# A change to a kernel

A Trainium2 kernel in Tile. Each change is traced through the code before it is run; then its result is given, and at the end why.

## The inputs

From the reference program:

~~~python
D_MODEL = 1024
BATCH = 1
SEQ = 2048
DEPTH = 2
GRID_W = 64
NA_HEADS = 8
NA_HEAD_DIM = 64
NA_WIN_ROWS = 8
NA_WIN_COLS = 16
NA_QBLOCK = 16
NA_KBLOCK = NA_QBLOCK + NA_WIN_COLS
WIDTH_A = NA_HEADS * NA_HEAD_DIM
GLA_HEADS = 4
GLA_DK = 64
GLA_DV = 128
GLA_RANK = 16
GLA_GATE_NORM = 16.0
WIDTH_B = GLA_HEADS * GLA_DV
HGRN_HEADS = 4
HGRN_DIM = 128
WIDTH_C = HGRN_HEADS * HGRN_DIM
SSD_HEADS = 8
SSD_HEAD_DIM = 64
SSD_GROUPS = 2
SSD_STATE = 128
SSD_CONV = 4
SSD_CHUNK = 64
WIDTH_D = SSD_HEADS * SSD_HEAD_DIM
SSD_CONV_CH = WIDTH_D + 2 * SSD_GROUPS * SSD_STATE
CONV_PAD = (SSD_CONV // 2, (SSD_CONV - 1) // 2)
REC_CHUNK = 16
N_EVEN = (DEPTH + 1) // 2
N_ODD = DEPTH // 2
EVEN_SPLITS = (WIDTH_A, WIDTH_A, WIDTH_A, WIDTH_A, GLA_HEADS * GLA_DK, GLA_HEADS * GLA_DK, WIDTH_B, WIDTH_B, GLA_RANK, GLA_RANK)
ODD_SPLITS = (WIDTH_C, WIDTH_C, WIDTH_C, WIDTH_C, WIDTH_C, WIDTH_D, SSD_CONV_CH, SSD_HEADS, SSD_HEADS)
DEEPNORM_ALPHA = (2 * DEPTH) ** 0.25
~~~

The reference program's inputs, by name, type and shape:

~~~text
x: float32 [1, 2048, 1024]
c: float32 [1, 1024]
ada_w: float32 [2, 1024, 3072]
ada_b: float32 [2, 3072]
ln_g: float32 [2, 1024]
ln_b: float32 [2, 1024]
e_w_in: float32 [1, 1024, 3616]
e_rpb: float32 [1, 8, 15, 31]
e_gla_w_up: float32 [1, 2, 16, 256]
e_gla_b: float32 [1, 2, 256]
e_gla_norm_g: float32 [1, 128]
e_w_out: float32 [1, 1024, 1024]
o_w_in: float32 [1, 1024, 4112]
hgrn_lb: float32 [2, 512]
o_hgrn_norm_g: float32 [1, 128]
o_conv_w: float32 [1, 4, 1024]
o_conv_b: float32 [1, 1024]
o_dt_bias: float32 [1, 2, 8]
o_a_log: float32 [1, 2, 8]
o_d_skip: float32 [1, 8]
o_ssm_norm_g: float32 [1, 512]
o_w_out: float32 [1, 1024, 1024]
~~~

## The kernel

This version passes the check below. Parts that the changes do not touch are left out, as marked.

~~~python
import math
from contextlib import ExitStack
import numpy as np
import concourse.bass as bass
import concourse.tile as tile
from concourse import mybir
from concourse._compat import with_exitstack
F32 = mybir.dt.float32
F32R = mybir.dt.float32r
I32 = mybir.dt.int32
AF = mybir.ActivationFunctionType
ALU = mybir.AluOpType
AX = mybir.AxisListType
PSUM = bass.MemoryType.PSUM
DRAM = bass.MemoryType.DRAM
P = 128
S = 2048
D = 1024
# ... lines 19 to 30 left out
def ada_sum(e, pool, wtag, wbufs, atag, csil, ada_w, part):
    nc = e.nc
    acc = pool.tile([P, D], F32, name="acc", tag=atag, bufs=wbufs)
    for d in range(ND):
# ... lines 35 to 38 left out
        else:
            nc.vector.scalar_tensor_tensor(acc, w, csil[:, d:d + 1], acc, ALU.mult, ALU.add)
    return acc
def ada_cols(e, pool, wtag, wbufs, atag, bank, csil, ada_w, b_col, name):
# ... lines 43 to 46 left out
    for part in range(2):
        acc = ada_sum(e, pool, wtag, wbufs, atag, csil, ada_w, part)
        pc = bank("adc")
        for j in range(ND):
            nc.tensor.matmul(pc[:, j:j + 1], acc[:, j * P:(j + 1) * P], e.ones[:, 0:1], start=True, stop=True)
        nc.vector.scalar_tensor_tensor(cols[:, part * ND:(part + 1) * ND], pc[:, :ND], float(part),
                                       bcol[:, part * ND:(part + 1) * ND], ALU.add, ALU.add)
    return cols
def ada_gate(e, pool, wtag, wbufs, atag, bank, csil, ada_w, b_row, name):
    nc = e.nc
    gate = pool.tile([P, D], F32, name="modg")
    nc.sync.dma_start(gate, b_row.broadcast_to([P, D]))
    acc = ada_sum(e, pool, wtag, wbufs, atag, csil, ada_w, 2)
    for j in range(2):
        pg = bank("adg")
        sl = slice(j * 512, (j + 1) * 512)
        nc.tensor.matmul(pg, e.ones, acc[:, sl], start=True, stop=True)
        nc.vector.tensor_tensor(gate[:, sl], pg, gate[:, sl], ALU.add)
    return gate
HALF = S // 2
WMAX = 272
class InProj:
    def __init__(self, e, st, x_dram, cols, w_flat, name):
        tc = e.tc
        self.e, self.x, self.cols, self.w = e, x_dram, cols, w_flat
        self.wp = st.enter_context(tc.tile_pool(name=f"wp{name}", bufs=1, reuse_waits="tile"))
        self.hp = st.enter_context(tc.tile_pool(name=f"hp{name}", bufs=1, reuse_waits="tile"))
        self.sp = st.enter_context(tc.tile_pool(name=f"sp{name}", bufs=1, reuse_waits="tile"))
        self.ps = st.enter_context(tc.tile_pool(name=f"pp{name}", bufs=1, reuse_waits="tile", space=PSUM))
        self.loaded = {}
    def build(self, half):
# ... lines 78 to 80 left out
        for g in range(2):
            r0 = half * HALF + g * 512
            for d0 in range(0, ND, 2):
                xt = self.wp.tile([P, 4, 2 * P], F32, name="xt", tag="wraw", bufs=e.raw_bufs)
                nc.sync.dma_start(xt, self.x[r0:r0 + 512, d0 * P:(d0 + 2) * P].rearrange("(t p) c -> p t c", p=P))
                for d in (d0, d0 + 1):
                    pt = self.ps.tile([P, 512], F32, name="pt", tag="o", bufs=e.o_bufs)
                    for i in range(4):
                        nc.tensor.transpose(pt[:, i * P:(i + 1) * P], xt[:, i, (d - d0) * P:(d - d0 + 1) * P], e.ident)
                    hf = self.sp.tile([P, 512], F32, name="hf", tag="st", bufs=e.st_bufs)
                    nc.vector.tensor_scalar(hf, pt, cols[:, 8 + d:9 + d], cols[:, d:d + 1], ALU.mult, ALU.add)
                    nc.scalar.copy(self.hH[g][:, d, :], hf)
                    nc.gpsimd.tensor_sub(self.hL[g][:, d, :], hf, self.hH[g][:, d, :].bitcast(F32))
    def load(self, u):
# ... lines 95 to 99 left out
        for j in range(2):
# ... lines 101 to 103 left out
            nc.scalar.copy(h[:, sl], raw)
            (nc.vector if e.wl_dve else nc.gpsimd).tensor_sub(l[:, sl], raw, h[:, sl].bitcast(F32))
        return [t.rearrange("p (d n) -> p d n", d=ND) for t in (h, l)]
    def block(self, u, wh, wl, half, g, i):
        e, nc, n = self.e, self.e.nc, u["n"]
        hH, hL = self.hH[g], self.hL[g]
        o = self.ps.tile([P, 512], F32, name="o", tag="o", bufs=e.o_bufs)
        sl = slice(i * P, (i + 1) * P)
        for d in range(ND):
# ... lines 113 to 118 left out
            for m, (a, b) in enumerate(ops):
# ... lines 120 to 135 left out
def ch_evac(e, dsts, funcs, scales, tiles=False):
    nc = e.nc
    def evac(ip, b, t0, o):
# ... lines 139 to 143 left out
        if funcs[b] == AF.Copy and (t0 // 512) % 2:
# ... lines 145 to 148 left out
        else:
            nc.scalar.activation(so, o, funcs[b], scale=scales[b])
        nc.sync.dma_start(dsts[b][:, t0:t0 + 512], st)
    return evac
def tok_evac(e, dst, n, func=AF.Copy, extra=None):
    nc = e.nc
    def evac(ip, t0, o):
        st = ip.sp.tile([P, 512], F32, name="st", tag="st", bufs=e.st_bufs)
        if func == AF.Copy and (t0 // P) % 2:
# ... lines 158 to 166 left out
        nc.sync.dma_start(dst[t0:t0 + P, :], st[:, :256])
        if extra is not None:
            extra(ip, t0, st[:, 256:n])
    return evac
CH = 128
SC = 4
SW = SC * CH
NSEG = S // SW
def view(t, off, dims, p0=0, p1=P):
    a = t[p0:p1]
    return bass.AP(tensor=a.tensor, offset=a.offset + off, ap=[list(a.ap[0])] + [list(d) for d in dims])
class Rec:
    def __init__(self, e, pool, ps, heads, gcol, diag_scale, cd, name):
        self.e, self.pool, self.ps, self.heads, self.gcol = e, pool, ps, heads, gcol
        self.diag_scale, self.name, self.cd, self.od = diag_scale, name, cd, 1 - cd
        dr = e.dram
        self.opart = [[dr.tile([P, SW], F32, name=f"op{name}_{h}_{s}") for s in range(NSEG)] for h in range(len(heads))]
        self.qo = [dr.tile([P, SW], F32, name=f"qb{name}_{s}") for s in range(NSEG)]
        self.uo = [dr.tile([P, SW], F32, name=f"ub{name}_{s}") for s in range(NSEG)]
        self.deco = e.const.tile([P, NSEG * SC], F32, name=f"decb{name}")
        self.ca = None
# ... lines 188 to 198 stand in the diff
                    col = c * CH + b * 32
                    nc.tensor.matmul(pts[hi][b * 32:(b + 1) * 32, c, :], lhs(p0, k, col, b), rhs(p0, k, col, b),
                                     start=True, stop=True, tile_position=(p0, b * 32))
# ... lines 202 to 245 stand in the diff
                    pt = self.bank("l64")[:, :SC * 64].rearrange("p (c i) -> p c i", c=SC)
                    for c in range(SC):
                        for b in range(2):
                            col = c * CH + b * 64
                            oc = c * CH + (1 - b) * 64
                            nc.tensor.matmul(pt[b * 64:(b + 1) * 64, c, :],
                                             Kp[p0:p0 + k, b * SW + col:b * SW + col + 64],
# ... lines 253 to 259 stand in the diff
            kv = view(Kp, 0, [[2 * s, n2], [1, s]])
            nc.vector.tensor_tensor(kv, kv, view(tcur, toff + nb + 1, [[2, n2], [0, s]]), ALU.mult)
            kv = view(Kp, SW + s, [[2 * s, n2], [1, s]])
            nc.gpsimd.tensor_tensor(kv, kv, view(tcur, toff, [[2, n2], [0, s]]), ALU.mult)
            nc.gpsimd.tensor_tensor(view(T, tnext, [[n2, 2], [1, n2]]),
                                    view(tcur, toff, [[nb, 2], [2, n2]]),
                                    view(tcur, toff + 1, [[nb, 2], [2, n2]]), ALU.mult)
            tcur, toff, nb = T, tnext, n2
            tnext += 2 * n2
        cd, od = self.cd, self.od
        nc.gpsimd.tensor_copy(self.deco[:, sg * SC:(sg + 1) * SC], T[:, toff + (1 - od) * SC:toff + (2 - od) * SC])
        nc.sync.dma_start(self.qo[sg], Q[:, (1 - od) * SW:(2 - od) * SW])
        KT = pool.tile([P, 2, SC, CH], F32, name="KT", tag="KT", bufs=e.kt_bufs)
        for d in range(2):
            pk = self.bank("pk").rearrange("p (c k) -> p c k", c=SC)
            for c in range(SC):
                nc.tensor.transpose(pk[:, c, :], Kp[:, d * SW + c * CH:d * SW + (c + 1) * CH], e.ident)
            if d == 0:
                nc.scalar.copy(KT[:, d], pk)
            else:
                nc.vector.tensor_copy(KT[:, d], pk)
        pus = []
        for d in range(2):
            pu = self.bank("pu").rearrange("p (c v) -> p c v", c=SC)
            for c in range(SC):
                for hi, (p0, k, *_r) in enumerate(heads):
                    nc.tensor.matmul(pu[p0:p0 + k, c, :], KT[:, d, c, p0:p0 + k], v[:, c, hi * CH:(hi + 1) * CH],
                                     start=True, stop=True, tile_position=(0, p0))
            pus.append(pu)
        uo = pool.tile([P, SW], F32, name="uo", tag="uo", bufs=e.oo_bufs)
        nc.scalar.copy(uo, pus[od].rearrange("p c v -> p (c v)"))
        nc.sync.dma_start(self.uo[sg], uo)
        if self.ca is None:
            self.ca = pool.tile([P, CH], F32, name="ca", tag=f"ca{self.name}", bufs=2)
            nc.gpsimd.memset(self.ca, 0.0)
        before = self.scan(pool, "stw", e.stw_bufs, "ca", cd, lambda c: T[:, toff + (1 - cd) * SC + c:][:, :1],
                           lambda c: pus[cd][:, c, :])
# ... lines 297 to 303 stand in the diff
            oo = pool.tile([P, SW], F32, name="oo", tag="uo", bufs=e.oo_bufs)
            nc.scalar.copy(oo, po.rearrange("p c v -> p (c v)"))
            nc.sync.dma_start(self.opart[hi][sg], oo)
    def scan(self, pool, tag, bufs, ctag, d, dec, u):
        nc = self.e.nc
        stw = pool.tile([P, SC - 1, CH], F32, name="stw", tag=tag, bufs=bufs)
        nxt = pool.tile([P, CH], F32, name=ctag, tag=f"ca{self.name}", bufs=2)
        order = list(range(SC)) if d == 0 else list(range(SC - 1, -1, -1))
        st = [getattr(self, ctag)] + [stw[:, x, :] for x in range(SC - 1)] + [nxt]
        before = {}
        for x, c in enumerate(order):
            before[c] = st[x]
# ... lines 316 to 339 stand in the diff
            for c in range(SC):
# ... lines 341 to 358 stand in the diff
        cs = slice(sg * SW, (sg + 1) * SW)
        q = pool.tile([P, SW], F32, name="q", tag="q", bufs=2)
        nc.sync.dma_start(q, q_d[:, cs])
        F = pool.tile([P, 2 * SW], F32, name="F", tag="F", bufs=2)
        Q = pool.tile([P, 2 * SW], F32, name="Q", tag="Q", bufs=e.q_bufs)
        Kp = pool.tile([P, 2 * SW], F32, name="Kp", tag="Kp", bufs=2)
        kd = pool.tile([P, SW], F32, name="kd", tag="kd", bufs=1)
        for d, z in enumerate((zf_d, zb_d)):
            nc.sync.dma_start(Kp[:, d * SW:(d + 1) * SW], z[:, cs])
            nc.sync.dma_start(F[:, (1 - d) * SW:(2 - d) * SW], z[:, cs])
        nc.scalar.activation(Kp, Kp, AF.Sigmoid, scale=-1.0)
        nc.scalar.activation(F, F, AF.Sigmoid)
        nc.vector.tensor_scalar(F, F, ub, lb, ALU.mult, ALU.add)
        nc.vector.tensor_scalar(Kp, Kp, ub, None, ALU.mult)
        nc.gpsimd.tensor_tensor(kd, Kp[:, :SW], Kp[:, SW:], ALU.add)
        nc.vector.tensor_tensor(Q.rearrange("p (a b) -> p a b", a=2), F.rearrange("p (a b) -> p a b", a=2),
                                q.unsqueeze(1).broadcast_to([P, 2, SW]), ALU.mult)
        return q, F, Q, Kp, kd
    return prep
def gla_prep(e, pool, bank, q_d, k_d, lr_d, wup, bcol):
    nc = e.nc
    def prep(sg):
        cs = slice(sg * SW, (sg + 1) * SW)
        q = pool.tile([P, SW], F32, name="q", tag="q", bufs=2)
        nc.sync.dma_start(q, q_d[:, cs])
        F = pool.tile([P, 2 * SW], F32, name="F", tag="F", bufs=2)
        Q = pool.tile([P, 2 * SW], F32, name="Q", tag="Q", bufs=e.q_bufs)
        Kp = pool.tile([P, 2 * SW], F32, name="Kp", tag="Kp", bufs=2)
        kd = pool.tile([P, SW], F32, name="kd", tag="kd", bufs=2)
        nc.sync.dma_start(kd, k_d[:, cs])
        m = Q
        for d in range(2):
            lr = pool.tile([16, SW], F32, name="lr", tag="lr", bufs=1)
            nc.sync.dma_start(lr, lr_d[d, :, cs])
            nc.gpsimd.tensor_copy(Kp[:, d * SW:(d + 1) * SW], kd)
            o = (1 - d) * SW
            pz = bank("pz")
            nc.tensor.matmul(pz, wup[:, d, :], lr, start=True, stop=True)
            nc.vector.tensor_scalar(m[:, o:o + SW], pz, bcol[:, d:d + 1], 0.0, ALU.add, ALU.min)
            nc.scalar.activation(F[:, o:o + SW], pz, AF.Abs, bias=bcol[:, d:d + 1])
        nc.scalar.activation(F, F, AF.Exp, scale=-1.0)
        nc.scalar.activation(F, F, AF.Ln, bias=1.0)
        nc.gpsimd.tensor_tensor(m, m, F, ALU.subtract)
        nc.scalar.activation(F, m, AF.Exp, scale=1.0 / 16.0)
        nc.vector.tensor_tensor(Q.rearrange("p (a b) -> p a b", a=2), F.rearrange("p (a b) -> p a b", a=2),
                                q.unsqueeze(1).broadcast_to([P, 2, SW]), ALU.mult)
        return q, F, Q, Kp, kd
    return prep
def v_loader(e, pool, v_d, n):
    nc = e.nc
    def v_load(sg):
        v = pool.tile([P, SC, n], F32, name="v", tag="v", bufs=e.v_bufs)
        nc.sync.dma_start(v, v_d[sg * SW:(sg + 1) * SW, :].rearrange("(c p) n -> p c n", p=P))
# ... lines 412 to 426 left out
def na_index():
    idx = np.full((P, NA_TAB), -1, np.int64)
    for rg in (0, 1, 3):
        for n in (0, 1, 3):
            off = NA_TOFF[NA_RT[rg], NA_CT[n]]
            for qi in range(P):
                r, c = 8 * rg + qi // 16, 16 * n + qi % 16
                rs = min(max(r - 4, 0), 24)
                cs = min(max(c - 8, 0), 48)
                for kr in range(rs, rs + 8):
                    for kc in range(cs, cs + 16):
                        p = (kr - NA_R0[rg]) * NA_W[n] + kc - NA_C0[n]
                        idx[qi, off + p] = (kr - r + 7) * 31 + (kc - c + 15)
    return idx
def na_block(e, pool, ps, bank, rg, hp, q_d, k_d, v_d, vcol, gate_d, tab_d, y_d):
    nc = e.nc
    nr = NA_NR[rg]
    nb = nr // 4
    ts_ = slice(rg * 512, (rg + 1) * 512)
    k0 = NA_R0[rg] * 64
    rt = NA_RT[rg]
# ... lines 448 to 451 left out
    gate = pool.tile([P, 512], F32, name="nag", tag="nag", bufs=2)
    nc.sync.dma_start(gate, gate_d[:, ts_])
    o0, o1 = NA_TOFF[rt, 0], NA_TOFF[rt, 2] + nr * 24
    tabs = []
    for h in range(2):
        t = pool.tile([P, 1280], F32, name="nat", tag="nat", bufs=2)
        nc.sync.dma_start(t[:, :o1 - o0], tab_d[2 * hp + h, :, o0:o1])
        tabs.append(t)
    vs = pool.tile([P, 4, 4, P], F32, name="nav", tag="nav", bufs=2)
    for n in range(4):
        w = NA_W[n]
        for b in range(nb):
            r = NA_R0[rg] // 4 + b
# ... lines 465 to 470 left out
    nc.scalar.copy(qH, q)
    nc.vector.tensor_sub(qL, q, qH.bitcast(F32))
    nc.scalar.copy(kH[:, :nr * 64], k[:, :nr * 64])
    nc.vector.tensor_sub(kL[:, :nr * 64], k[:, :nr * 64], kH[:, :nr * 64].bitcast(F32))
    kHv, kLv = (t.rearrange("p (r c) -> p r c", c=64) for t in (kH, kL))
    yp = ps.tile([P, 4, P], F32, name="nay", tag="nay", bufs=e.nay_bufs)
    for h in range(2):
        p0 = 64 * h
        sl = slice(p0, p0 + 64)
# ... lines 480 to 482 left out
        for n in range(4):
# ... lines 484 to 486 left out
            sc = bank("nas")
            qs = slice(n * P, (n + 1) * P)
            ks = (slice(0, nr), slice(NA_C0[n], NA_C0[n] + w))
            for m, (a, b) in enumerate(((qH, kHv), (qH, kLv), (qL, kHv))):
                nc.tensor.matmul(sc[:, :nk], a[sl, qs], b[sl, ks[0], ks[1]], start=m == 0, stop=m == 2,
                                 tile_position=(p0, 0))
            p = pool.tile([P, 512], F32, name="nap", tag="nap", bufs=e.nap_bufs)
            nc.vector.tensor_tensor_reduce(p[:, :nk], sc[:, :nk], tabs[h][:, off:off + nk], -1.0, 3.0e38,
                                           ALU.add, ALU.min, mx[:, n:n + 1])
            nc.scalar.activation(p[:, :nk], p[:, :nk], AF.Exp, bias=mx[:, n:n + 1], scale=-1.0,
                                 accum_out=sm[:, n:n + 1])
            pr.append(p)
        nc.vector.reciprocal(sm, sm)
        for n in range(4):
# ... lines 501 to 503 left out
            nc.gpsimd.tensor_tensor(p[:, :nk], p[:, :nk], sm[:, n:n + 1].broadcast_to([P, nk]), ALU.mult)
            pt = ps.tile([P, 4, P], F32, name="napt", tag="napt", bufs=e.napt_bufs)
            for b in range(nb):
                nc.tensor.transpose(pt[:4 * w, b, :], p[:, b * 4 * w:(b + 1) * 4 * w], e.ident)
            pts = pool.tile([P, 4, P], F32, name="napts", tag="napts", bufs=3)
            if n % 2:
                nc.vector.tensor_copy(pts[:4 * w, :nb], pt[:4 * w, :nb])
            else:
                nc.scalar.copy(pts[:4 * w, :nb], pt[:4 * w, :nb])
            for b in range(nb):
                nc.tensor.matmul(yp[sl, n, :], vs[:4 * w, n, b, p0:p0 + 64], pts[:4 * w, b, :],
                                 start=b == 0, stop=b == nb - 1, tile_position=(0, p0))
    yo = pool.tile([P, 512], F32, name="nayo", tag="nayo", bufs=2)
    gv = gate.rearrange("p (r n c) -> p n r c", n=4, c=16)
# ... lines 518 to 520 left out
class OutProj:
    def __init__(self, e, pool, bank, w_dram, gate, lng_d, lnb_d, y_d, x_d, out_d):
        nc = e.nc
        self.e, self.pool, self.bank = e, pool, bank
# ... lines 525 to 527 left out
        for c in range(ND):
            raw = pool.tile([P, D], F32, name="woraw", tag="yr", bufs=2)
            nc.sync.dma_start(raw, w_dram[c * P:(c + 1) * P, :])
            nc.vector.tensor_tensor(raw, raw, gate, ALU.mult)
            nc.scalar.copy(self.wH[:, c], raw)
            nc.gpsimd.tensor_sub(self.wL[:, c], raw, self.wH[:, c].bitcast(F32))
        self.lng = pool.tile([P, D], F32, name="lng")
        nc.sync.dma_start(self.lng, lng_d.broadcast_to([P, D]))
        self.lnb = pool.tile([P, D], F32, name="lnb")
        nc.sync.dma_start(self.lnb, lnb_d.broadcast_to([P, D]))
    def tile(self, t):
        e, nc, pool = self.e, self.e.nc, self.pool
        sl = slice(t * P, (t + 1) * P)
        yr = pool.tile([P, ND, P], F32, name="yr", tag="yr", bufs=2)
        nc.sync.dma_start(yr, self.y[:, sl].rearrange("(c p) t -> p c t", p=P))
        xr = pool.tile([P, D], F32, name="xr", tag="xr", bufs=2)
        nc.sync.dma_start(xr, self.x[sl, :])
        yH = pool.tile([P, ND, P], F32R, name="yH", tag="yH", bufs=e.yh_bufs)
        yL = pool.tile([P, ND, P], F32R, name="yL", tag="yL", bufs=e.yh_bufs)
        nc.scalar.copy(yH, yr)
        nc.vector.tensor_sub(yL, yr, yH.bitcast(F32))
        r = pool.tile([P, D], F32, name="r", tag="r", bufs=2)
        st = pool.tile([P, 2, 6], F32, name="bst", tag="bst", bufs=2)
        for n in range(2):
            ns = slice(n * 512, (n + 1) * 512)
            o = self.bank("oo")
            for c in range(ND):
                for m, (a, b) in enumerate(((yH, self.wH), (yH, self.wL), (yL, self.wH))):
                    nc.tensor.matmul(o, a[:, c, :], b[:, c, ns], start=c == 0 and m == 0, stop=c == ND - 1 and m == 2)
            nc.vector.scalar_tensor_tensor(r[:, ns], xr[:, ns], ALPHA, o, ALU.mult, ALU.add)
            nc.vector.bn_stats(st[:, n], r[:, ns])
        mv = pool.tile([P, 2], F32, name="mv", tag="mv", bufs=2)
        nc.vector.bn_aggr(mv, st)
        rs = pool.tile([P, 2], F32, name="rs", tag="rs", bufs=2)
        nc.gpsimd.tensor_scalar(rs[:, 0:1], mv[:, 1:2], 1e-5, None, ALU.add)
        nc.gpsimd.tensor_tensor(rs[:, 0:1], rs[:, 0:1], e.mhalf[:, 0:1], ALU.pow)
        nc.vector.scalar_tensor_tensor(rs[:, 1:2], mv[:, 0:1], -1.0, rs[:, 0:1], ALU.mult, ALU.mult)
        nc.scalar.activation(r, r, AF.Identity, bias=rs[:, 1:2], scale=rs[:, 0:1])
        nc.vector.tensor_tensor(r, r, self.lng, ALU.mult)
        nc.gpsimd.tensor_tensor(r, r, self.lnb, ALU.add)
        nc.sync.dma_start(self.out[sl, :], r)
NC = S // P
class Ssd:
    def __init__(self, e, gcol, dz, y_d):
        self.e, self.dz, self.y, self.gcol = e, dz, y_d, gcol
# ... lines 573 to 577 left out
    def steps(self, pool, tp, bank, dt_raw, dtb_d, alog_d, dskip_d):
        e, nc = self.e, self.e.nc
        W = NC * 16
        row = pool.tile([P, 16], F32, name="dtrow")
        nc.sync.dma_start(row, dtb_d.broadcast_to([P, 16]))
        nea = pool.tile([P, 16], F32, name="nea")
        nc.sync.dma_start(nea, alog_d.broadcast_to([P, 16]))
# ... lines 585 to 594 left out
        nc.scalar.activation(ab, ab, AF.Exp, scale=-1.0)
# ... lines 596 to 616 left out
        for nm, m, d in (("kf", "gt", 0), ("qf", "le", 0), ("kb", "lt", 1), ("qb", "ge", 1)):
            pt = bank("sp")
# ... lines 619 to 624 left out
        pt = bank("sp")
# ... lines 626 to 628 left out
    def conv(self, pool, bank, sg, xbc, cw, cb):
        e, nc = self.e, self.e.nc
        t0 = sg * SW
        lo, hi = max(t0 - 2, 0), min(t0 + SW + 1, S)
        for i in range(8):
# ... lines 634 to 641 left out
            for k in (1, 2, 3):
                nc.vector.scalar_tensor_tensor(acc, xr[:, k:k + SW], cw[:, i, k:k + 1], acc, ALU.mult, ALU.add)
            nc.scalar.activation(xr[:, 0:SW], acc, AF.Sigmoid)
            nc.vector.tensor_tensor(acc, acc, xr[:, 0:SW], ALU.mult)
            if i >= 4:
                nc.sync.dma_start(self.xc[i - 4][:, t0:t0 + SW], acc)
            if i < 6:
                pt = bank("cvt")
                for c in range(SC):
                    nc.tensor.transpose(pt[:, c * P:(c + 1) * P], acc[:, c * P:(c + 1) * P], e.ident)
                tt = pool.tile([P, SW], F32, name="cvtt", tag="cvt", bufs=1)
                nc.scalar.copy(tt, pt)
                nc.sync.dma_start(self.tok[t0:t0 + SW, i * P:(i + 1) * P].rearrange("(c p) n -> p c n", p=P),
                                  tt.rearrange("p (c n) -> p c n", c=SC))
    def backward(self, c, pool, bank):
        nc = self.e.nc
        if c == NC - 1:
            self.sb = pool.tile([P, 512], F32, name="sb", tag="sb", bufs=2)
            nc.gpsimd.memset(self.sb, 0.0)
        nc.sync.dma_start(self.sbd[c], self.sb)
        if c:
            tk = pool.tile([P, 768], F32, name="tk", tag="tk", bufs=1)
            nc.sync.dma_start(tk, self.tok[c * P:(c + 1) * P, :])
            pu = self.update(c, 1, tk, tk[:, 512:], pool, bank)
            new = pool.tile([P, 512], F32, name="sb", tag="sb", bufs=2)
            self.step(new, self.sb, c, 1, pu)
            self.sb = new
    def update(self, c, d, x, b, pool, bank):
# ... lines 670 to 672 left out
        nc.gpsimd.tensor_tensor(xw, x[:, :512].rearrange("p (h q) -> p h q", h=8),
                                ed[:, c, :].unsqueeze(2).broadcast_to([P, 8, 64]), ALU.mult)
        pu = bank("pu")
# ... lines 676 to 679 left out
    def step(self, new, old, c, d, pu):
        nc = self.e.nc
        h8 = lambda t: t.rearrange("p (h q) -> p h q", h=8)
        dec = self.tot[:, c, d * 8:(d + 1) * 8].unsqueeze(2).broadcast_to([P, 8, 64])
        nc.gpsimd.tensor_tensor(h8(new), h8(old), dec, ALU.mult)
        nc.vector.tensor_tensor(new, new, pu, ALU.add)
    def local(self, c, pool, bank):
# ... lines 687 to 697 left out
        k.sb = pool.tile([P, 512], F32, name="sbl", tag="sbl", bufs=2)
        nc.sync.dma_start(k.sb, self.sbd[c])
        pcb = bank("pcb")
# ... lines 701 to 703 left out
        for g in range(2):
            pd = bank("pd")
            for d, (m1, m2) in enumerate((("gt", "le"), ("lt", "ge"))):
# ... lines 707 to 709 left out
                nc.gpsimd.tensor_tensor(rH, e.tri[m2].unsqueeze(1).broadcast_to([P, 4, P]),
                                        self.aH[:, c, h0:h0 + 4].unsqueeze(2).broadcast_to([P, 4, P]), ALU.mult)
                for h in range(4):
                    nc.scalar.activation(rL[:, h], e.tri[m2], AF.Copy, scale=self.aL[:, c, h0 + h:h0 + h + 1])
# ... lines 714 to 718 left out
            for h in range(4):
                hh = g * 4 + h
                nc.scalar.activation(w[:, h], e.tri["le"], AF.Copy, scale=self.dt[:, c, hh:hh + 1])
                nc.vector.scalar_tensor_tensor(w[:, h], e.tri["ge"], self.dt[:, c, 8 + hh:9 + hh], w[:, h],
                                               ALU.mult, ALU.add)
            nc.vector.tensor_tensor(E, E, pcb[:, g * P:(g + 1) * P].unsqueeze(1).broadcast_to([P, 4, P]), ALU.mult)
            nc.vector.tensor_tensor(w, w, E, ALU.mult)
            k.w.append(w)
    def forward(self, c, pool, bank):
# ... lines 728 to 731 left out
        tk, bc, dz, sb = k.tk, k.bc, k.dz, k.sb
# ... lines 733 to 735 left out
        py = bank("py")
        for hh in range(8):
            nc.tensor.matmul(py[:, hh * 64:(hh + 1) * 64], k.w[hh // 4][:, hh % 4], tk[:, hh * 64:(hh + 1) * 64],
                             start=True, stop=True)
        acc = pool.tile([P, 512], F32, name="yacc", tag="yacc", bufs=2)
        nc.gpsimd.tensor_tensor(h8(acc), h8(tk[:, :512]), self.dskip.unsqueeze(2).broadcast_to([P, 8, 64]), ALU.mult)
        nc.vector.tensor_tensor(acc, py, acc, ALU.add)
        for d, st in ((0, self.sf), (1, sb)):
            po = bank("pin")
            for g in range(2):
                nc.tensor.matmul(po[:, g * 256:(g + 1) * 256], bc[:, 2 + g], st[:, g * 256:(g + 1) * 256],
                                 start=True, stop=True)
            t = pool.tile([P, 512], F32, name="ti", tag="ti", bufs=2)
            eq = self.ed["qf" if d == 0 else "qb"][:, c, :].unsqueeze(2).broadcast_to([P, 8, 64])
            nc.vector.tensor_tensor(h8(t), h8(po), eq, ALU.mult)
            nc.gpsimd.tensor_tensor(acc, acc, t, ALU.add)
        if c < NC - 1:
            pu = self.update(c, 0, tk, tk[:, 512:], pool, bank)
# ... lines 754 to 757 left out
        ss = pool.tile([P, 1], F32, name="sss", tag="sss", bufs=2)
        sq = pool.tile([P, 512], F32, name="ssq", tag="ssq", bufs=1)
        nc.scalar.activation(sq, acc, AF.Square, accum_out=ss)
        nc.gpsimd.tensor_scalar(ss, ss, 1.0 / 512, 1e-6, ALU.mult, ALU.add)
        nc.gpsimd.tensor_tensor(ss, ss, e.mhalf[:, 0:1], ALU.pow)
        nc.scalar.activation(acc, acc, AF.Copy, scale=ss)
        pt = bank("pt")
        for i in range(4):
            nc.tensor.transpose(pt[:, i * P:(i + 1) * P], acc[:, i * P:(i + 1) * P], e.ident)
        yo = pool.tile([P, 4, P], F32, name="syo", tag="syo", bufs=2)
        nc.vector.tensor_tensor(yo, pt.rearrange("p (a b) -> p a b", a=4),
                                self.gcol.unsqueeze(2).broadcast_to([P, 4, P]), ALU.mult)
# ... lines 770 to 796 left out
def unit_layout(w, us):
    parts = []
    for _, _, cols in us:
        parts.append(np.ascontiguousarray(w[:, cols].reshape(ND, P, len(cols)).transpose(1, 0, 2)).reshape(-1))
    return np.concatenate(parts)
TRI = ("gt", "lt", "le", "ge")
@with_exitstack
def trunk(ctx, tc, i, out):
# ... lines 805 to 808 left out
    cp = e.const = ctx.enter_context(tc.tile_pool(name="const", bufs=1, reuse_waits="tile"))
    dr = e.dram = ctx.enter_context(tc.tile_pool(name="dram", bufs=1, space=DRAM))
# ... lines 811 to 814 left out
    e.ident = const("ident", [P, P])
    e.ones = cp.tile([P, P], F32, name="ones")
    nc.vector.memset(e.ones, 1.0)
    e.mhalf = cp.tile([P, 16], F32, name="mhalf")
    nc.gpsimd.memset(e.mhalf, -0.5)
# ... lines 820 to 822 left out
    C = AF.Copy
    def banks(pool, tag, bufs):
        return lambda name: pool.tile([P, 512], F32, name=name, tag=tag, bufs=bufs)
    with tc.tile_pool(name="ada0", bufs=1, reuse_waits="tile") as tp, tc.tile_pool(name="ada0s", bufs=1, space=PSUM, reuse_waits="tile") as tps:
        cols = ada_cols(e, tp, "adw", 8, "acc", banks(tps, "b", 2), csil, i["ada_w"][0], i["ada_bc"][0], "0")
# ... lines 828 to 836 left out
    with ExitStack() as st:
        lp = st.enter_context(tc.tile_pool(name="glac", bufs=1, reuse_waits="tile"))
        e.lmask = lp.tile([P, 5, 32], I32, name="lmask")
        gw = lp.tile([16, 2, 256], F32, name="gw")
        gb = lp.tile([P, 2, 2], F32, name="gb")
        for t, n in ((e.lmask, "lmask"), (gw, "gla_w"), (gb, "gla_b")):
            nc.sync.dma_start(t, i[n])
        ip = InProj(e, st, i["x"], cols, i["e_w"], "e")
        mp = st.enter_context(tc.tile_pool(name="gla", bufs=1, reuse_waits="tile"))
        mps = st.enter_context(tc.tile_pool(name="glaps", bufs=1, space=PSUM, reuse_waits="tile"))
        e.o_bufs, e.rg_bufs, e.rf_bufs, e.q_bufs, e.kt_bufs, e.oo_bufs, e.v_bufs, e.stw_bufs, e.raw_bufs, e.st_bufs = 2, 2, 2, 2, 1, 1, 1, 1, 2, 4
        def lr_extra(d):
            cur = {}
            def extra(ip, t0, col):
                if t0 % 512 == 0:
                    cur[0] = ip.ps.tile([P, 512], F32, name="lrp", tag="o", bufs=e.o_bufs)
                r = (t0 % 512) // P
                nc.tensor.transpose(cur[0][:16, r * P:(r + 1) * P], col, e.ident)
                if r == 3:
                    s = ip.sp.tile([P, 512], F32, name="lrs", tag="st", bufs=e.st_bufs)
                    nc.vector.tensor_copy(s[:16], cur[0][:16])
                    nc.sync.dma_start(lr[d, :, t0 - 384:t0 + 128], s[:16])
            return extra
        for t in range(2):
            U[f"bqk{t}"]["evac"] = ch_evac(e, [bq[t], bk[t]], [C, C], [0.125, 1.0])
            U[f"bv{t}"]["evac"] = tok_evac(e, bv[t], 272, extra=lr_extra(t))
            U[f"av{t}"]["evac"] = tok_evac(e, av[t], 256)
            U[f"bg{t}"]["evac"] = ch_evac(e, bg[2 * t:2 * t + 2], [AF.Silu] * 2, [1.0] * 2)
            U[f"ag{t}"]["evac"] = ch_evac(e, ag[2 * t:2 * t + 2], [AF.Silu] * 2, [1.0] * 2)
            U[f"aq{t}"]["evac"] = ch_evac(e, aq[2 * t:2 * t + 2], [C] * 2, [0.125] * 2, True)
            U[f"ak{t}"]["evac"] = ch_evac(e, ak[2 * t:2 * t + 2], [C] * 2, [1.0] * 2)
        recs = [Rec(e, mp, mps, [(64 * j, 64, bg[2 * t + j], y[512 + (2 * t + j) * P:512 + (2 * t + j + 1) * P])
                                 for j in range(2)], gg, 2.0, 0, f"g{t}") for t in range(2)]
# ... lines 870 to 878 stand in the diff
        for half in range(2):
            ip.head([U["bqk0"], U["bqk1"]], half)
            for nm in ("bv0", "bv1"):
                ip.unit(U[nm], half)
            for sg in (2 * half, 2 * half + 1):
                for t in range(2):
                    recs[t].pass_a(sg, preps[t], vls[t], t)
            if half == 0:
                units("bg0 bg1 ag0 ag1 aq0 ak0 aq1 ak1 av0 av1", 0)
# ... lines 888 to 895 stand in the diff
        mp = st.enter_context(tc.tile_pool(name="na", bufs=1, reuse_waits="tile"))
        mps = st.enter_context(tc.tile_pool(name="naps", bufs=1, space=PSUM, reuse_waits="tile"))
        sbank, obank = banks(mps, "nas", 3), banks(mps, "oo", 2)
        e.nap_bufs, e.napt_bufs, e.nay_bufs, e.yh_bufs = 6, 2, 1, 1
        gate = ada_gate(e, wp, "yr", 2, "r", obank, csil, i["ada_w"][0], i["ada_br"][0], "0")
        op = None
        for rg in (3, 2, 1, 0):
            for hp in range(4):
                na_block(e, mp, mps, sbank, rg, hp, aq[hp], ak[hp], av[hp // 2], (hp % 2) * P, ag[hp], i["na_tab"],
                         y[hp * P:(hp + 1) * P])
            if op is None:
                op = OutProj(e, wp, obank, i["e_w_out"], gate, i["ln_g"][0], i["ln_b"][0], y, i["x"], x1)
            for t in range(4 * rg + 3, 4 * rg - 1, -1):
                op.tile(t)
            if rg == 2:
                cols = ada_cols(e, wp, "yr", 2, "r", obank, csil, i["ada_w"][1], i["ada_bc"][1], "1")
    e.silu_by_sigmoid = True
    U = unit_table(o_units())
    cq, cf, cb_, cg = ([chd(f"c{x}{h}") for h in range(4)] for x in ("q", "f", "b", "g"))
    xbc = [chd(f"xbc{j}") for j in range(8)]
    ci, dz = ([dr.tile([S, 256], F32, name=f"{x}{h}") for h in range(2)] for x in ("ci", "dz"))
# ... lines 917 to 921 left out
    for m in ("gt", "lt"):
        e.trir[m] = cp.tile([P, P], F32R, name=f"r_{m}")
        nc.scalar.copy(e.trir[m], e.tri[m])
    y = dr.tile([D, S], F32, name="yy")
    sp = ctx.enter_context(tc.tile_pool(name="ssdc", bufs=1, reuse_waits="tile"))
    with ExitStack() as st:
        lp = st.enter_context(tc.tile_pool(name="hgrnc", bufs=1, reuse_waits="tile"))
# ... lines 929 to 934 left out
        nc.vector.tensor_tensor(hl, hl, mx.unsqueeze(1).broadcast_to([P, 2, 4]), ALU.subtract)
        nc.scalar.activation(hl, hl, AF.Exp)
        nc.vector.tensor_tensor(mx, hl[:, 0], hl[:, 1], ALU.add)
        nc.vector.reciprocal(mx, mx)
        nc.vector.tensor_tensor(hl, hl, mx.unsqueeze(1).broadcast_to([P, 2, 4]), ALU.mult)
        nc.vector.tensor_tensor(lb, hl[:, 0], hl[:, 1], ALU.add)
        nc.vector.tensor_tensor(lb, lb, hl[:, 0], ALU.subtract)
        nc.vector.tensor_scalar(ub, lb, -1.0, 1.0, ALU.mult, ALU.add)
        cw = lp.tile([P, 8, 4], F32, name="cw")
        cbias = lp.tile([P, 8], F32, name="cbias")
        e.lmask = lp.tile([P, 5, 32], I32, name="lmask")
        for t, n in ((e.lmask, "lmask"), (cw, "conv_w"), (cbias, "conv_b")):
            nc.sync.dma_start(t, i[n])
        ip = InProj(e, st, x1, cols, i["o_w"], "o")
        mp = st.enter_context(tc.tile_pool(name="hgrn", bufs=1, reuse_waits="tile"))
        mps = st.enter_context(tc.tile_pool(name="hgrnps", bufs=1, space=PSUM, reuse_waits="tile"))
        e.o_bufs, e.rg_bufs, e.rf_bufs, e.q_bufs, e.kt_bufs, e.oo_bufs, e.v_bufs, e.stw_bufs, e.raw_bufs, e.st_bufs = 3, 2, 1, 2, 1, 1, 1, 1, 2, 4
        e.cv_bufs = 2
        xbank = banks(mps, "sd", 1)
        def dt_extra(d):
            def extra(ip, t0, col):
                nc.vector.tensor_copy(dt_raw[:, t0 // P, d * 8:(d + 1) * 8], col)
# ... lines 957 to 965 left out
        recs = [Rec(e, mp, mps, [(0, P, cg[h], y[h * P:(h + 1) * P])], hg, 1.0, 1, f"h{h}") for h in range(4)]
        def hgrn(h, half):
            for sg in (2 * half + 1, 2 * half):
                recs[h].pass_a(sg, hgrn_prep(e, mp, cq[h], cf[h], cb_[h], lb[:, h:h + 1], ub[:, h:h + 1]),
                               v_loader(e, mp, ci[h // 2][:, (h % 2) * P:(h % 2 + 1) * P], P), sg % 2)
        sd = Ssd(e, sg_, dz, y[512:1024])
        sd.xwtag = "cvt"
        def conv(sg):
            sd.conv(mp, xbank, sg, xbc, cw, cbias)
        def back(sg):
            for c in range(4 * sg + 3, 4 * sg - 1, -1):
                sd.backward(c, mp, xbank)
        def units(names, half):
            for nm in names.split():
                ip.unit(U[nm], half)
        ip.head([U["ci0"], U["ci1"]], 1)
        for h, nm in enumerate(("qf0 b0", "qf1", "qf2 b1", "qf3")):
            units(nm, 1)
            hgrn(h, 1)
        units("x0 x1 x2 x3", 1)
        conv(3)
        units("g0 g1 dz0 dz1", 1)
        ip.head([U["ci0"], U["ci1"]], 0)
        sd.steps(sp, mp.tile([P, 4, NC, 16], F32, name="dtt", tag="KT", bufs=1), xbank, dt_raw,
                 i["dt_bias"], i["a_log"], i["d_skip"])
        units("qf0 b0", 0)
        hgrn(0, 0)
        units("x0 x1 x2 x3", 0)
        back(3)
        conv(2)
        for h, nm in ((1, "qf1"), (2, "qf2 b1"), (3, "g0 qf3")):
            units(nm, 0)
            hgrn(h, 0)
            back(3 - h)
# ... lines 1000 to 1011 stand in the diff
        mp = st.enter_context(tc.tile_pool(name="ssd2", bufs=1, reuse_waits="tile"))
        mps = st.enter_context(tc.tile_pool(name="ssd2s", bufs=1, space=PSUM, reuse_waits="tile"))
        obank = banks(mps, "oo", 2)
        tags = {"pcb": ("sc", 1), "pd": ("sa", 2), "py": ("sy", 1), "pin": ("si", 2), "pu": ("si", 2), "pt": ("sc", 1)}
        def sbank(name):
            tag, bufs = tags[name]
            return mps.tile([P, 512], F32, name=name, tag=tag, bufs=bufs)
        gate = ada_gate(e, wp, "yr", 2, "r", obank, csil, i["ada_w"][1], i["ada_br"][1], "1")
        e.yh_bufs = 1
        sd.xwtag = "xw"
        op = OutProj(e, wp, obank, i["o_w_out"], gate, i["ln_g"][1], i["ln_b"][1], y, x1, out)
        sd.local(0, mp, sbank)
        for c in range(NC):
            if c + 1 < NC:
                sd.local(c + 1, mp, sbank)
            sd.forward(c, mp, sbank)
            op.tile(c)
def layout(inp):
    f = lambda n: np.ascontiguousarray(inp[n])
    r = {}
    r["x"] = f("x")[0]
    r["c"] = np.ascontiguousarray(f("c")[0].reshape(ND, P).T)
# ... lines 1034 to 1052 left out
    r["conv_b"] = np.ascontiguousarray(f("o_conv_b")[0].reshape(8, P).T)
# ... lines 1054 to 1056 left out
    r["ssm_g"] = np.ascontiguousarray(f("o_ssm_norm_g")[0].reshape(4, P).T)
    r["ident"] = np.eye(P, dtype=np.float32)
    a = np.arange(P)
    t, j = a[:, None], a[None, :]
    for nm, m in (("gt", t > j), ("lt", t < j), ("le", t <= j), ("ge", t >= j)):
# ... lines 1062 to 1068 left out
    r["lmask"] = lm
# ... lines 1070 to 1083 left out
~~~

## The check

Each version is built for the chip and then run in the instruction-level simulator with its race detector on. The run must end, and the outputs must be finite and agree with the reference within bounds. A version can fail by a data race, a semaphore race, a deadlock, NaN or inf, wrong values, a read of memory that it has not written, or a refusal by the build. The simulator fills memory that was never written with NaN and refuses most reads of bytes that still belong to an earlier tile. Tile gives a tile its slot at its first write; tiles of one tag take their slots in the order in which the code first writes them, while other ready work may be reordered; a deadlock over slots is found when the kernel is built.

## Change 1, to the kernel above

~~~diff
--- before.py
+++ after.py
@@ -188,11 +188,12 @@
         self.cb = None
     def bank(self, name):
         return self.ps.tile([P, 512], F32, name=name, tag="rg", bufs=self.e.rg_bufs)
-    def fbank(self):
-        return self.ps.tile([P, 512], F32, name="fine", tag=f"rf{self.par}", bufs=self.e.rf_bufs)
     def blocks(self, lhs, rhs):
-        nc = self.e.nc
-        pts = [self.fbank()[:, :SC * 32].rearrange("p (c i) -> p c i", c=SC) for _ in self.heads]
+        nc, nh = self.e.nc, len(self.heads)
+        if self.slot % 4 == 0:
+            self.fine = [self.ps.tile([P, 4, SC, 32], F32, name="fine", tag=f"rf{self.par}", bufs=nh) for _ in self.heads]
+        pts = [t[:, self.slot % 4] for t in self.fine]
+        self.slot += 1
         for c in range(SC):
             for hi, (p0, k, *_r) in enumerate(self.heads):
                 for b in range(4):
@@ -202,44 +203,47 @@
         return pts
     def pass_a(self, sg, prep, v_load, par):
         e, nc, pool, heads = self.e, self.e.nc, self.pool, self.heads
-        self.par = par
+        self.par, self.slot = par, 0
         nh = len(heads)
         q, F, Q, Kp, kd = prep(sg)
         v = v_load(sg)
         T = pool.tile([P, 2 * SW], F32, name="T", tag=f"T{par}", bufs=1)
-        S32 = [pool.tile([P, SC, 32], F32, name="S32", tag=f"S32{par}", bufs=nh) for _ in heads]
-        Sf = [pool.tile([P, SC, CH], F32, name="Sf", tag=f"Sf{par}", bufs=nh) for _ in heads]
+        S32 = pool.tile([P, nh, SC, 32], F32, name="S32", tag=f"S32{par}", bufs=1)
+        Sf = pool.tile([P, nh, SC, CH], F32, name="Sf", tag=f"Sf{par}", bufs=1)
         pt = self.blocks(lambda p0, k, col, b: q[p0:p0 + k, col:col + 32],
                          lambda p0, k, col, b: kd[p0:p0 + k, col:col + 32])
         for hi in range(nh):
-            nc.scalar.activation(S32[hi], pt[hi], AF.Copy, scale=self.diag_scale)
+            nc.scalar.activation(S32[:, hi], pt[hi], AF.Copy, scale=self.diag_scale)
         tcur, toff, nb, tnext = F, 0, SW, 0
         for lev in range(7):
             s = 1 << lev
             n2 = nb // 2
             if s <= 16:
-                km = pool.tile([P, SW], F32, name="km", tag=f"km{par}", bufs=1)
-                qm = pool.tile([P, SW], F32, name="qm", tag=f"qm{par}", bufs=1)
+                if lev % 2:
+                    km, qm = F[:, :SW], F[:, SW:]
+                else:
+                    km = pool.tile([P, SW], F32, name="km", tag=f"km{par}", bufs=1)
+                    qm = pool.tile([P, SW], F32, name="qm", tag=f"qm{par}", bufs=1)
                 sel = [[2 * s, SW // (2 * s)], [SW + s, 2], [1, s]]
                 nc.scalar.copy(km.rearrange("p (g h s) -> p g h s", h=2, s=s), view(Kp, 0, sel))
                 nc.vector.tensor_copy(qm.rearrange("p (g h s) -> p g h s", h=2, s=s), view(Q, 0, sel))
                 pt = self.blocks(lambda p0, k, col, b: km[p0:p0 + k, col:col + 32],
                                  lambda p0, k, col, b: qm[p0:p0 + k, col:col + 32])
                 for hi in range(nh):
-                    nc.vector.copy_predicated(S32[hi], e.lmask[:, lev, :].unsqueeze(1).broadcast_to([P, SC, 32]), pt[hi])
+                    nc.vector.copy_predicated(S32[:, hi], e.lmask[:, lev, :].unsqueeze(1).broadcast_to([P, SC, 32]),
+                                              pt[hi])
                 if s == 16:
-                    for hi in range(nh):
-                        for b in range(4):
-                            nc.gpsimd.tensor_copy(Sf[hi][b * 32:(b + 1) * 32, :, b * 32:(b + 1) * 32],
-                                                  S32[hi][b * 32:(b + 1) * 32])
+                    for b in range(4):
+                        nc.gpsimd.tensor_copy(Sf[b * 32:(b + 1) * 32, :, :, b * 32:(b + 1) * 32],
+                                              S32[b * 32:(b + 1) * 32])
             elif s == 32:
                 pt = self.blocks(lambda p0, k, col, b: Kp[p0:p0 + k, (b % 2) * SW + col:(b % 2) * SW + col + 32],
                                  lambda p0, k, col, b: Q[p0:p0 + k, (1 - b % 2) * SW + col + (32 if b % 2 == 0 else -32):]
                                  [:, :32])
-                for hi in range(nh):
-                    for b in range(4):
-                        sb = b ^ 1
-                        nc.scalar.copy(Sf[hi][b * 32:(b + 1) * 32, :, sb * 32:(sb + 1) * 32],
+                for b in range(4):
+                    sb = b ^ 1
+                    for hi in range(nh):
+                        nc.scalar.copy(Sf[b * 32:(b + 1) * 32, hi, :, sb * 32:(sb + 1) * 32],
                                        pt[hi][b * 32:(b + 1) * 32])
             else:
                 for hi, (p0, k, *_r) in enumerate(heads):
@@ -253,7 +257,7 @@
                                              Q[p0:p0 + k, (1 - b) * SW + oc:(1 - b) * SW + oc + 64],
                                              start=True, stop=True, tile_position=(p0, b * 64))
                     for b in range(2):
-                        nc.scalar.copy(Sf[hi][b * 64:(b + 1) * 64, :, (1 - b) * 64:(2 - b) * 64],
+                        nc.scalar.copy(Sf[b * 64:(b + 1) * 64, hi, :, (1 - b) * 64:(2 - b) * 64],
                                        pt[b * 64:(b + 1) * 64])
             qv = view(Q, 0, [[SW + s, 2], [2 * s, n2], [1, s]])
             nc.vector.tensor_tensor(qv, qv, view(tcur, toff + 1, [[nb - 1, 2], [2, n2], [0, s]]), ALU.mult)
@@ -297,7 +301,7 @@
         for hi, (p0, k, *_r) in enumerate(heads):
             po = self.bank("po").rearrange("p (c v) -> p c v", c=SC)
             for c in range(SC):
-                nc.tensor.matmul(po[:, c, :], Sf[hi][:, c, :], v[:, c, hi * CH:(hi + 1) * CH], start=True, stop=False)
+                nc.tensor.matmul(po[:, c, :], Sf[:, hi, c, :], v[:, c, hi * CH:(hi + 1) * CH], start=True, stop=False)
                 qo = (1 - cd) * SW + c * CH
                 nc.tensor.matmul(po[:, c, :], Q[p0:p0 + k, qo:qo + CH], before[c][p0:p0 + k, :],
                                  start=False, stop=True, tile_position=(p0, 0))
@@ -316,24 +320,26 @@
             nc.vector.scalar_tensor_tensor(st[x + 1], st[x], dec(c), u(c), ALU.mult, ALU.add)
         setattr(self, ctag, nxt)
         return before
-    def pass_b(self, sg, pool, bank, tags):
-        e, nc, heads, od = self.e, self.e.nc, self.heads, self.od
-        t0 = sg * SW
+def pass_b(e, recs, sg, pool, bank, tags):
+    nc = e.nc
+    t0 = sg * SW
+    work = []
+    for x, rc in enumerate(recs):
         def tile_(name, shape):
-            tag, bufs = tags[name]
+            tag, bufs = tags[x][name]
             return pool.tile(shape, F32, name=name, tag=tag, bufs=bufs)
         uo = tile_("uol", [P, SC, CH])
-        nc.sync.dma_start(uo, self.uo[sg].rearrange("p (c v) -> p c v", c=SC))
+        nc.sync.dma_start(uo, rc.uo[sg].rearrange("p (c v) -> p c v", c=SC))
         qo = tile_("qol", [P, SW])
-        nc.sync.dma_start(qo, self.qo[sg])
-        if self.cb is None:
-            self.cb = pool.tile([P, CH], F32, name="cb", tag=f"ca{self.name}", bufs=2)
-            nc.gpsimd.memset(self.cb, 0.0)
-        before = self.scan(pool, *tags["stwb"], "cb", od, lambda c: self.deco[:, sg * SC + c:sg * SC + c + 1],
-                           lambda c: uo[:, c, :])
-        for hi, (p0, k, gate, y) in enumerate(heads):
+        nc.sync.dma_start(qo, rc.qo[sg])
+        if rc.cb is None:
+            rc.cb = pool.tile([P, CH], F32, name="cb", tag=f"ca{rc.name}", bufs=2)
+            nc.gpsimd.memset(rc.cb, 0.0)
+        before = rc.scan(pool, *tags[x]["stwb"], "cb", rc.od, lambda c: rc.deco[:, sg * SC + c:sg * SC + c + 1],
+                         lambda c: uo[:, c, :])
+        for hi, (p0, k, gate, y) in enumerate(rc.heads):
             op = tile_("opl", [P, SC, CH])
-            nc.sync.dma_start(op, self.opart[hi][sg].rearrange("p (c v) -> p c v", c=SC))
+            nc.sync.dma_start(op, rc.opart[hi][sg].rearrange("p (c v) -> p c v", c=SC))
             gt = tile_("gt", [P, SW])
             nc.sync.dma_start(gt, gate[:, t0:t0 + SW])
             po = bank("pob").rearrange("p (c v) -> p c v", c=SC)
@@ -341,18 +347,20 @@
                 nc.tensor.matmul(po[:, c, :], qo[p0:p0 + k, c * CH:(c + 1) * CH], before[c][p0:p0 + k, :],
                                  start=True, stop=True, tile_position=(p0, 0))
             nc.vector.tensor_tensor(op, po, op, ALU.add)
-            ss = pool.tile([P, SC], F32, name="ss", tag="ss", bufs=2)
-            sq = tile_("sq", [P, CH])
-            for c in range(SC):
-                nc.scalar.activation(sq, op[:, c, :], AF.Square, accum_out=ss[:, c:c + 1])
-            nc.gpsimd.tensor_scalar(ss, ss, 1.0 / CH, 1e-6, ALU.mult, ALU.add)
-            nc.gpsimd.tensor_tensor(ss, ss, e.mhalf[:, :SC], ALU.pow)
-            nc.gpsimd.tensor_tensor(op, op, ss.unsqueeze(2).broadcast_to([P, SC, CH]), ALU.mult)
-            py = bank("pyb")
-            for c in range(SC):
-                nc.tensor.transpose(py[:, c * CH:(c + 1) * CH], op[:, c, :], e.ident)
-            nc.vector.scalar_tensor_tensor(gt, py, self.gcol, gt, ALU.mult, ALU.mult)
-            nc.sync.dma_start(y[:, t0:t0 + SW], gt)
+            work.append((rc, tile_, op, gt, y))
+    for rc, tile_, op, gt, y in work:
+        ss = pool.tile([P, SC], F32, name="ss", tag="ss", bufs=4)
+        sq = tile_("sq", [P, CH])
+        for c in range(SC):
+            nc.scalar.activation(sq, op[:, c, :], AF.Square, accum_out=ss[:, c:c + 1])
+        nc.gpsimd.tensor_scalar(ss, ss, 1.0 / CH, 1e-6, ALU.mult, ALU.add)
+        nc.gpsimd.tensor_tensor(ss, ss, e.mhalf[:, :SC], ALU.pow)
+        nc.gpsimd.tensor_tensor(op, op, ss.unsqueeze(2).broadcast_to([P, SC, CH]), ALU.mult)
+        py = bank("pyb")
+        for c in range(SC):
+            nc.tensor.transpose(py[:, c * CH:(c + 1) * CH], op[:, c, :], e.ident)
+        nc.vector.scalar_tensor_tensor(gt, py, rc.gcol, gt, ALU.mult, ALU.mult)
+        nc.sync.dma_start(y[:, t0:t0 + SW], gt)
 def hgrn_prep(e, pool, q_d, zf_d, zb_d, lb, ub):
     nc = e.nc
     def prep(sg):
@@ -870,9 +878,9 @@
         preps = [gla_prep(e, mp, recs[t].bank, bq[t], bk[t], lr, gw[:, :, t * P:(t + 1) * P], gb[:, t, :])
                  for t in range(2)]
         vls = [v_loader(e, mp, bv[t], 256) for t in range(2)]
-        btags = {"uol": ("km0", 1), "qol": ("km1", 1), "stwb": ("T0", 1), "opl": ("F", 2), "gt": ("Q", 2), "sq": ("T1", 1)}
-        def bbank(name):
-            return mps.tile([P, 512], F32, name=name, tag="rf0" if name == "pob" else "rf1", bufs=2)
+        btags = [{"uol": (f"T{t}", 1), "qol": (f"km{t}", 1), "stwb": (f"qm{t}", 1), "sq": (f"S32{t}", 1),
+                  "opl": (("F", "Kp")[t], 2), "gt": (("Q", "kd")[t], 2)} for t in range(2)]
+        bbank = banks(mps, "rg", 2)
         def units(names, half):
             for nm in names.split():
                 ip.unit(U[nm], half)
@@ -888,8 +896,7 @@
                 continue
             units("bg0 bg1 aq0", 1)
             for sg, nms in ((3, "ak0 aq1"), (2, "ak1 av0"), (1, "av1 ag0"), (0, "ag1")):
-                for t in range(2):
-                    recs[t].pass_b(sg, mp, bbank, btags)
+                pass_b(e, recs, sg, mp, bbank, btags)
                 units(nms, 1)
     with ExitStack() as st:
         wp = st.enter_context(tc.tile_pool(name="po0", bufs=1, reuse_waits="tile"))
@@ -1000,12 +1007,11 @@
             if h < 3:
                 conv(2 - h)
         units("g1", 0)
-        btags = {"uol": ("T0", 1), "qol": ("T1", 1), "stwb": ("km0", 1), "opl": ("F", 2), "gt": ("Q", 2), "sq": ("km1", 1)}
-        def bbank(name):
-            return mps.tile([P, 512], F32, name=name, tag="rg", bufs=2)
+        btags = [{"uol": (f"T{t}", 1), "qol": (f"km{t}", 1), "stwb": (f"qm{t}", 1), "sq": (f"S32{t}", 1),
+                  "opl": (("F", "Kp")[t], 2), "gt": ("Q", 2)} for t in range(2)]
         for sg, nms in ((0, "dz0"), (1, ""), (2, "dz1"), (3, "")):
-            for h in range(4):
-                recs[h].pass_b(sg, mp, bbank, btags)
+            for h in (0, 2):
+                pass_b(e, recs[h:h + 2], sg, mp, banks(mps, "rg", 2), btags)
             units(nms, 0)
     with ExitStack() as st:
         wp = st.enter_context(tc.tile_pool(name="po1", bufs=1, reuse_waits="tile"))
~~~

### Trace

1. The hunks in order.
- `blocks`: `fbank` goes; one PSUM tile `fine` [P,4,SC,32] per head, tag `rf{par}`, `bufs=nh`, quarter chosen by `self.slot % 4`.
- `pass_a`: `slot` reset; `S32` and `Sf` become one tile with a head axis, `bufs=1`; odd levels use halves of `F` as `km`, `qm`; GpSimd copy merged over heads; ScalarE loops swapped.
- Level 6 copy and `po` matmul: index `Sf[:, hi]`.
- `pass_b`: free function over several `recs`, two phases joined by `work`; `ss` gets 4 bufs.
- GLA `btags`: per rec; `bbank` becomes tag `rg`, 2 bufs.
- GLA call: one `pass_b` per `sg` over both recs.
- HGRN `btags` per rec; calls on pairs of recs.

2. Slots of `fine`. `blocks` runs seven times per `pass_a`: diagonal (slot 0), levels 0 to 4 (slots 1 to 5), level 5 (slot 6). Allocation happens at slots 0 and 4; quarters are 0,1,2,3, then 0,1,2. A tile is 4·4·32·4 = 2048 bytes, one bank. GLA: `rf0`, `rf1` with nh = 2 give 4 banks, plus `o` 2 and `rg` 2: 8. HGRN: 1+1, `o` 3, `rg` 2, `sd` 1: 8. Both fit as before. The second allocation waits on the `copy_predicated` of level 2, which precedes it in the code and needs nothing later.

3. Do shared banks corrupt results? Every matmul in `blocks` has `start=True, stop=True`. The Trainium skill, "PSUM — Partial Sum Buffer", states that such a matmul clears written-bits over the bank, not data, so other quarters keep their values and nothing accumulates. Each head has its own tile, so row tiles p0 = 0 and 64 never share a bank. A TensorE write to quarter 1 and the ScalarE read of quarter 0 touch one bank of one tile; Tile serializes same-bank pairs of two engines within a tensor. Each read `pt[hi]` covers 128 partitions × SC × 32 columns, all written by the b and c loops.

4. Is `F` dead when level 1 overwrites it? `tcur` starts as `F`; level 0 reads it in the `qv`, two `kv` and `T` instructions, then `tcur, toff, nb = T, tnext, n2`. From level 1 on only `T` is read. Levels 1 and 3 write `F[:, :SW]` (ScalarE) and `F[:, SW:]` (VectorE), both after the level 0 readers in program order on a tracked tile. The `rearrange` of a [P,512] slice into (g,2,s) matches `sel`: s = 2 gives 128·2·2 = 512, s = 8 gives 32·2·8 = 512. Levels 0, 2, 4 still allocate `km{par}`, `qm{par}`, so both tags exist for step 7. The lambdas are consumed inside the same trip.

5. Merged GpSimd copy. Destination `Sf[32b:32b+32, :, :, 32b:32b+32]` has free dims (nh,4,32) with steps 512,128,1; source `S32[32b:32b+32]` is (nh,4,32) contiguous. Both SBUF, same partitions, three free dims, within the four-dim operand layout. Coverage of `Sf` per head: diagonal 32-blocks at level 4, `b ^ 1` blocks at level 5, off-diagonal 64-blocks at level 6: all 128×128 written before `Sf[:, hi, c, :]` is read. `S32[:, hi]` is fully written by the diagonal copy first.

6. Closures in `pass_b`. `tile_` reads `x` late: in the second loop `x` is 1 for every entry, so every `sq` takes `tags[1]["sq"]` = (`S321`, 1). That tag has `bufs=1` in `pass_a` with par = 1, and size 1024 bytes (GLA) or 512 (HGRN) against 512 for `sq`. The `sq` tiles are written only by ScalarE, one after another, and never read; each release follows its last `Square`. The result is unaffected. The `dec` and `u` lambdas run inside `rc.scan` while `rc` and `uo` are current.

7. Tag counts and sizes, GLA. `T{t}` 1, `km{t}` 1, `qm{t}` 1, `F` 2, `Kp` 2, `Q` `e.q_bufs` = 2, `kd` 2 in `gla_prep`: each equals its `btags` entry. `uol` 2048 bytes in `T` (4096), `qol` 2048 in `km`, `stwb` 1536 in `qm` (2048), `opl` 2048 in `F`/`Kp` (4096), `gt` 2048 in `Q` (4096) or `kd` (2048). No tag grows; `S32`, `Sf` keep their totals; `ss` adds two slots of 16 bytes before padding. The tag `ss` appears with `bufs=4` only; SSD uses `sss`.

8. Slot cycle in GLA? One call holds four `op` and four `gt` until phase two. Rec 0: two `op` on `F` (2 slots), two `gt` on `Q` (2). Rec 1: two `op` on `Kp` (2), two `gt` on `kd` (2). Exactly enough. All `pass_a` calls are complete in program order, so these slots come free. For sg = 2 the `op` loads wait on the transposes of sg = 3 and the `gt` loads on its `y` stores, both earlier in the code. Tag `rg`: order of first writes is po, po, po, po, py×4. Each `po` is released by `tensor_tensor(op, po, op)`, which needs only the `op` load, whose slot is free by the count above. Each `py` is released by the gate multiply, needing `gt`, already loaded. No wait points forward.

9. Slot cycle in HGRN? Per call two recs, one head each: `op` on `F` and on `Kp`, two `gt` on `Q` with 2 slots. For h = 2 the two `gt` loads wait on the stores of the h = 0 call. `kd` has `bufs=1` in `hgrn_prep` and is not borrowed here. `pass_a` uses par = `sg % 2`, so `T0/1`, `km0/1`, `qm0/1`, `S321` all exist with one buf. `ca{rc.name}` has 2 slots: final `ca` has no later use, `cb` and `nxt` alternate, first trip included, as the memset and scan lines are carried over per rec.

10. Values and order. Each rec still sees sg 3,2,1,0 (GLA, `od` = 1) and 0,1,2,3 (HGRN, `od` = 0). `po` matmuls in GLA write one bank from one row tile p0; the two heads take separate `bank("pob")` tiles. `rc.gcol`, `gt`, `y` travel with the entry in `work`. `uo`, `qo`, `stw` of rec 0 and rec 1 now sit on different tags, and `qo` and `stw` are read by both heads in phase one before any reuse. The engine neighbours change only in order; all waits are generated from tile accesses, and no hand-written wait is removed. The bodies of `ip.unit` are partly left out and use separate pools.

11. Weighing. No slot count falls short, PSUM stays at 8 banks, every read has a prior writer. The late-bound `x` only moves the scratch `sq`. The riskiest new access is the overwrite of `F` by `km`, `qm` at level 1, closed by `tcur, toff, nb = T, tnext, n2`; next is the quarter sharing of `fine`, closed by one tile per head and `start=True, stop=True`. Residual risk lies in a build refusal of the merged copy or in the exactly full slot counts of step 8. The version is expected to pass.

Verdict before the run: it passes the check (chance of passing: 77 in 100).

### Result

The version passed the check.

## Why change 1 passed

A near version failed with a data race:

~~~text
PsumBankConflict: PSUM bank conflict (core 0): PE WRITE(fine_1187) and the earlier PE WRITE(fine_1187) both use PSUM bank 4, partitions 0-31, and nothing orders them: the earlier instruction is PE instruction #297 and engine PE is only synchronized with PE instructions through #248. PSUM collision: two Tensor Engine matmuls from different row tiles (stationary operands at SBUF partitions 0 and 64, tiling mode 64x32) write the same PSUM bank quadrant (partitions 0-31 and 0-31) without ordering. The PE array runs different row tiles of one tiling mode concurrently; on trn2 this is NRT error 1004 (PSUM_COLLISION) at 4 or more fp32 columns per matmul and silently wrong sums at 1-2 columns.
[cut]
~~~

From that version to this one (the hunks that bear on the fault; 3 others are left out):

~~~diff
--- before.py
+++ after.py
@@ -191,8 +191,7 @@
     def blocks(self, lhs, rhs):
         nc, nh = self.e.nc, len(self.heads)
-        slots = 4 // nh
-        if self.slot % slots == 0:
-            self.fine = self.ps.tile([P, slots, nh, SC, 32], F32, name="fine", tag=f"rf{self.par}", bufs=self.e.rf_bufs)
-        pt = self.fine[:, self.slot % slots]
+        if self.slot % 4 == 0:
+            self.fine = [self.ps.tile([P, 4, SC, 32], F32, name="fine", tag=f"rf{self.par}", bufs=nh) for _ in self.heads]
+        pts = [t[:, self.slot % 4] for t in self.fine]
         self.slot += 1
         for c in range(SC):
@@ -200,7 +199,7 @@
                 for b in range(4):
                     col = c * CH + b * 32
-                    nc.tensor.matmul(pt[b * 32:(b + 1) * 32, hi, c, :], lhs(p0, k, col, b), rhs(p0, k, col, b),
+                    nc.tensor.matmul(pts[hi][b * 32:(b + 1) * 32, c, :], lhs(p0, k, col, b), rhs(p0, k, col, b),
                                      start=True, stop=True, tile_position=(p0, b * 32))
-        return pt
+        return pts
     def pass_a(self, sg, prep, v_load, par):
         e, nc, pool, heads = self.e, self.e.nc, self.pool, self.heads
~~~

The tightest place is `fine` in `blocks`. GLA has two heads, at `p0` = 0 and 64 with k = 64, and these start partitions of the stationary operands, which `tile_position=(p0, b * 32)` names, put them in different row tiles of TensorE while both write output partitions `b * 32:(b + 1) * 32`.

The deciding rule: two matmuls of one tiling mode from different row tiles must not write one bank and quadrant without ordering. The message states it, and the Trainium skill, "PSUM — Partial Sum Buffer", agrees: error 1004 from 4 fp32 columns per matmul upward. These matmuls write 32.

The near version held both heads in one tile `[P, slots, nh, SC, 32]`, 2·2·4·32·4 = 2048 bytes, one bank. The message names two PE writes to `fine_1187`, bank 4, partitions 0-31, stationary operands at partitions 0 and 64: the b = 0 matmuls of the two heads into `pt[b * 32:(b + 1) * 32, hi, c, :]`.

This version allocates with `bufs=nh) for _ in self.heads]` and writes `pts[hi]`. Each head owns a full bank of 4·4·32·4 = 2048 bytes, so its quarters are all written from one row tile, with `start=True, stop=True`. The kernel before the change was protected by one `fbank()` per head. The pass comes from the simulator; the chip was not run.

The trace in hindsight. The forecast was right. Step 3 decided it: one tile per head keeps row tiles 0 and 64 out of one bank, the fault the near version hit. Step 11 ranked that place second, behind the reuse of `F`. The result settles the two doubts of step 11: the build accepted the merged GpSimd copy into `Sf`, and the exactly full slot counts of step 8 gave no deadlock. Step 2's total of 8 banks and step 10 rested on left-out lines of `InProj` for any further PSUM tag; the build's acceptance covers both.

To carry over. When a change packs several matmul outputs into one PSUM tile to save banks, list the row of `tile_position` for every writer of that tile. Writers of one tiling mode from different row tiles must not share output partitions and a bank without ordering between them.
